# A change to a kernel

A Trainium2 kernel in raw Bass. Each change is traced through the code before it is run; then its result is given, and at the end why.

## The inputs

From the reference program:

~~~python
D_MODEL = 1024
BATCH = 1
SEQ = 1024
DEPTH = 2
GRID_W = 64
CTX_LEN = 256
N_EVEN = (DEPTH + 1) // 2
N_ODD = DEPTH // 2
D_FF = -(-(8 * D_MODEL) // (3 * 256)) * 256
NORM_EPS = 1e-6
D_HY = D_MODEL // 2
HY_ORDER = 2
HY_SHORT = 3
HY_EMB = 33
HY_BANDS = (HY_EMB - 1) // 2
HY_FILTER_ORDER = 64
HY_FAST_DECAY = 0.3
HY_SLOW_DECAY = 1.5
HY_TARGET = 1e-2
MLA_HEADS = 8
MLA_NOPE = 64
MLA_ROPE = 32
MLA_V = 64
MLA_Q_RANK = 384
MLA_KV_RANK = 256
MLA_SCALE = (MLA_NOPE + MLA_ROPE) ** -0.5
ROPE_AXIS = MLA_ROPE // 2
ROPE_BASE = 10000.0
Q_BLOCK = 128
EVEN_IN = (HY_ORDER + 1) * D_HY + MLA_Q_RANK + MLA_KV_RANK + MLA_ROPE
EVEN_MIX = D_HY + MLA_HEADS * MLA_V
D_RNN = 1280
RG_BLOCKS = 10
RG_BW = D_RNN // RG_BLOCKS
RG_CONV = 4
RG_C = 8.0
kernel_name = 'hybrid_hyena_mla_rglru_flow_block'
~~~

The reference program's inputs, by name, type and shape:

~~~text
x: float32 [1, 1024, 1024]
c: float32 [1, 1024]
ctx: float32 [1, 256, 1024]
c_ctx: float32 [1024]
ada_w: float32 [2, 1024, 6144]
ada_b: float32 [2, 6144]
norm1_g: float32 [2, 1024]
norm2_g: float32 [2, 1024]
ffn_w_in: float32 [2, 1024, 5632]
ffn_w_out: float32 [2, 2816, 1024]
ev_w_in: float32 [1, 1024, 2208]
hy_short_w: float32 [1, 3, 1536]
hy_short_b: float32 [1, 1536]
hy_w1: float32 [1, 33, 64]
hy_b1: float32 [1, 64]
hy_w2: float32 [1, 64, 64]
hy_b2: float32 [1, 64]
hy_w3: float32 [1, 64, 1024]
hy_freq: float32 [1, 64]
hy_bias: float32 [1, 2, 512]
mla_q_norm_g: float32 [1, 384]
mla_w_uq: float32 [1, 384, 768]
mla_kv_norm_g: float32 [1, 256]
mla_w_ukv: float32 [1, 256, 1024]
mla_qk_g_q: float32 [1, 96]
mla_qk_g_k: float32 [1, 96]
ev_w_out: float32 [1, 1024, 1024]
rg_w_in: float32 [1, 1024, 2560]
rg_conv_w: float32 [1, 4, 1280]
rg_conv_b: float32 [1, 1280]
rg_w_a: float32 [1, 2, 10, 128, 128]
rg_b_a: float32 [1, 2, 1280]
rg_w_x: float32 [1, 2, 10, 128, 128]
rg_b_x: float32 [1, 2, 1280]
rg_lambda: float32 [1, 2, 1280]
rg_w_out: float32 [1, 1280, 1024]
~~~

## The kernel

This version passes the check below. Parts that the changes do not touch are left out, as marked.

~~~python
import math
from contextlib import ExitStack, contextmanager
import numpy as np
import concourse.bass as bass
from concourse import mybir
F32 = mybir.dt.float32
F32R = mybir.dt.float32r
ACT = mybir.ActivationFunctionType
ALU = mybir.AluOpType
AX_X = mybir.AxisListType.X
P = 128
D = 1024
KT = D // P
LAT, CTX = 1024, 256
T = LAT + CTX
# ... lines 16 to 28 left out
D_RNN = 1280
RT = D_RNN // P
# ... lines 31 to 33 left out
BANK = 512
# ... lines 35 to 51 left out
SS0 = 2000
# ... lines 53 to 57 left out
R0 = H0 + 2 * KT * T
# ... lines 59 to 73 left out
        self.name, self.pairs, self.uses = name, pairs, uses
# ... lines 75 to 83 left out
    _p.w0, _p.a0, _p.last = _w, _a, _p is PHASES[-1]
# ... lines 85 to 100 left out
        before = self.n
# ... lines 102 to 114 left out
class Kernel:
    def __init__(self, nc, ctx, dram):
        self.nc, self.ctx, self.d, self.placed, self.past = nc, ctx, dram, {}, []
        self.bank = ctx.enter_context(nc.psum_tensor("bank", [P, 8, BANK], F32))
        self.acc = [self.bank[:, 3 * s:3 * s + 3, :].rearrange("p b n -> p (b n)") for s in range(2)]
        self.w = [self.at(f"w_raw{s}", W0 + s * WS, [P, WS]) for s in range(2)]
        self.w_hi = [self.at(f"w_hi{s}", S0 + 2 * s * WS, [P, WS], F32R) for s in range(2)]
        self.w_lo = [self.at(f"w_lo{s}", S0 + (2 * s + 1) * WS, [P, WS], F32R) for s in range(2)]
# ... lines 123 to 133 left out
        self.w_full = [self.sem(f"weights_landed{s}") for s in range(2)]
        self.split_hi = [self.sem(f"weights_hi{s}") for s in range(2)]
        self.split_lo = [self.sem(f"weights_lo{s}") for s in range(2)]
        self.half_done, self.hi_ready = self.sem("half_done"), self.sem("hi_ready")
        self.acc_full = [self.sem(f"sums_ready{s}") for s in range(2)]
        self.acc_free = [self.sem(f"sums_read{s}") for s in range(2)]
# ... lines 140 to 166 left out
        CH = D_HY // 2
# ... lines 168 to 178 left out
    def at(self, name, word, shape, dt=F32):
        key = (word, tuple(shape), str(dt))
        if key not in self.placed:
            self.placed[key] = self.nc.alloc_sbuf_tensor_at(name, shape, dt, offset=BASE + 4 * word)
        return self.placed[key]
# ... lines 184 to 196 left out
def load_pair(k, e, p):
    for s in range(2):
        e.dma_start(k.w[s][:, :], k.d["weights"][p, s]).then_inc(k.w_full[s], 16)
def load_next(k, e, p):
    for s in range(2):
        e.wait_ge(k.split_lo[s], p + 1)
        e.dma_start(k.w[s][:, :], k.d["weights"][p + 1, s]).then_inc(k.w_full[s], 16)
# ... lines 204 to 206 left out
def full(use):
    return use + 2
def split_hi(k, e, s, pair, sem, count):
    e.wait_ge(k.w_full[s], pair * 16 + 16)
    e.wait_ge(sem, count)
    e.activation(k.w_hi[s][:, :], k.w[s][:, :], ACT.Copy).then_inc(k.split_hi[s], 1)
def split_lo(k, e, s, pair):
    e.wait_ge(k.split_hi[s], pair + 1)
    e.tensor_tensor(k.w_lo[s][:, :], k.w[s][:, :], k.w_hi[s][:, :].bitcast(F32), ALU.subtract
                    ).then_inc(k.split_lo[s], 1)
def product(k, e, s, out, kt, rhs, tokens, at=0, stride=P, first=True, last=True, ready=None, base=0):
    for kk in range(kt):
        if ready:
            e.wait_ge(ready, base + kk + 1)
        hi, lo = rhs(kk)
        c1 = at + kk * stride
        passes = ((k.w_hi[s], hi), (k.w_hi[s], lo), (k.w_lo[s], hi))
        for n, (w, x) in enumerate(passes):
            for c, m in CHUNKS[tokens]:
                mm = e.matmul(out[:, c:c + m], w[:, c1:c1 + P], x[:, c:c + m],
                              start=(first and kk == 0 and n == 0), stop=(last and kk == kt - 1 and n == 2))
    return mm
FIRST_ORDER = [(kk, s) for kk in range(KT - 2) for s in range(2)] + [(kk, s) for s in range(2) for kk in (KT - 2, KT - 1)]
def first_pair(k, e, pair, use, rhs, tokens, base):
    for s in range(2):
        e.wait_ge(k.split_lo[s], pair + 1)
        e.wait_ge(k.acc_free[s], use + 1)
    for kk, s in FIRST_ORDER:
        if s == 0:
            e.wait_ge(k.hi_ready, base + kk + 1)
        hi, lo = rhs(kk)
        c1 = kk * P
        passes = ((k.w_hi[s], hi), (k.w_lo[s], hi), (k.w_hi[s], lo))
        for n, (w, x) in enumerate(passes):
            if s == 0 and n == 2:
                e.wait_ge(k.h_ready, base + kk + 1)
# ... lines 243 to 245 left out
        if kk == KT - 1:
            mm.then_inc(k.acc_full[s], 1)
def item(k, e, s, pair, use, rhs, tokens, ready=None, base=0):
    e.wait_ge(k.split_lo[s], pair + 1)
    e.wait_ge(k.acc_free[s], use + 1)
    product(k, e, s, k.acc[s], KT, rhs, tokens, ready=ready, base=base).then_inc(k.acc_full[s], 1)
NORM_TILES = [NT, NT, NT, LAT // P]
SPARE_FIRST, SPARE_AHEAD, SPARE_BEHIND = 36, 20, 10
def spare(k, e, count, bank=0):
    for _ in range(count):
        e.matmul(k.bank[:, bank, 0:P], k.ones[:, :], k.ident[:, :], start=True, stop=True)
def spare_ahead(k, e, ph):
    e.wait_ge(k.acc_free[0], ph.a0 + ph.uses + 1)
    spare(k, e, SPARE_AHEAD)
class Norm:
# ... lines 261 to 299 left out
    def apply(self, k, e):
        def low(kk):
            e.wait_ge(k.hi_ready, self.h_base + kk + 1)
            for who, a, b in self.people:
                ins = e.scalar_tensor_tensor(
                    out=k.h_lo[:, kk, a:b], in0=self.xr[:, kk % 2, a:b], scalar=k.coef_b(self.n, who, kk),
                    in1=k.h_hi[:, kk, a:b].bitcast(F32), op0=ALU.add, op1=ALU.subtract)
            ins.then_inc(k.h_ready, 1)
# ... lines 308 to 367 left out
        for half in range(2):
# ... lines 369 to 391 left out
        part = k.mods[:, :].rearrange("p (m w) -> p m w", w=2)[:, 0:ADA_FIRST, :]
# ... lines 393 to 407 left out
        for who, first, count in ((0, 0, LATE), (1, LATE, BOTH)):
# ... lines 409 to 411 left out
        for n, who, at in ((2, 0, 0), (2, 1, 0), (3, 0, 24)):
# ... lines 413 to 480 left out
def prologue(k):
# ... lines 482 to 507 left out
    with nc.Block() as block:
# ... lines 509 to 529 left out
        def _(e):
            for s in range(2):
                e.sem_inc(k.acc_free[s], 1)
                e.sem_inc(k.acc_full[s], 1)
# ... lines 534 to 631 left out
        def _(e):
# ... lines 633 to 638 left out
            e.sem_inc(k.sq_ready, KT)
            e.sem_inc(k.ss_done, KT)
    k.sqs += KT
FILTER_PASSES = [(order, half) for order in range(2) for half in range(2)]
# ... lines 643 to 653 left out
        at = [(b, kk) for kk in range(4, KT)] + [(b + 1, kk) for kk in (3, 4)]
        for m in range(tiles):
            events[at[m]].append(("tile", p, m))
        at = [(b + 2, kk) for kk in range(2, KT)] + [(b + 3, kk) for kk in (1, 2, 3)]
# ... lines 658 to 661 left out
def even_in(k):
# ... lines 663 to 667 left out
    CH = D_HY // 2
# ... lines 669 to 679 left out
    centre, done, steps_sem, stored = k.sem("tap1"), k.sem("conv3_done"), k.sem("conv3_steps"), k.sem("u_stored")
# ... lines 681 to 683 left out
    w0, a0 = ph.w0, ph.a0
# ... lines 685 to 688 left out
    TILES = [(t + c * NT // 2, min(2, NT // 2 - t)) for t in range(0, NT // 2, 2) for c in range(2)]
# ... lines 690 to 702 left out
    with nc.Block() as block:
# ... lines 704 to 717 left out
        def _(e):
            def filter_inputs(p):
                order, half = FILTER_PASSES[p]
                cols = slice(order * D_HY + half * CH, order * D_HY + (half + 1) * CH)
                e.dma_start(win[:, :, :], d["window"][:, :, half * CH:(half + 1) * CH]).then_inc(pass_landed, 16)
# ... lines 723 to 725 left out
            e.sem_inc(uc_free, 2)
# ... lines 727 to 729 left out
            for i in range(CONV):
                e.wait_ge(done, i + 1)
                e.dma_start(d["u"][i], uc[:, i % 2, :]).then_inc(stored, 16)
                e.wait_ge(stored, 16 * (i + 1))
                e.sem_inc(uc_free, 1)
# ... lines 735 to 740 left out
        def _(e):
            def tile(i):
                s, pair = i % 2, i // 2
                e.wait_ge(k.split_lo[s], w0 + pair + 1)
                e.wait_ge(k.acc_free[s], a0 + pair + 1)
                for kk in range(KT):
                    hi, lo = k.rhs_h(kk)
# ... lines 748 to 751 left out
                    if kk == KT - 1:
                        mm.then_inc(k.acc_full[s], 1)
# ... lines 754 to 764 left out
            def filter_tile(p, m):
                first, count = TILES[m]
# ... lines 767 to 793 left out
        def _(e):
            def copy_spectrum(p, g):
                order, half = FILTER_PASSES[p]
# ... lines 797 to 808 left out
            for i in range(ITEMS):
                s, pair = i % 2, i // 2
# ... lines 811 to 814 left out
                e.wait_ge(k.acc_full[s], full(a0 + pair))
# ... lines 816 to 819 left out
                elif i < CONV + LT:
# ... lines 821 to 825 left out
                    e.activation(lat[:, i - CONV, :], k.acc[s][:, 0:T], ACT.Copy).then_inc(k.acc_free[s], 1)
                else:
                    e.activation(rope[0:ROPE, :], k.acc[s][0:ROPE, 0:T], ACT.Copy).then_inc(k.acc_free[s], 1)
# ... lines 829 to 837 left out
        def _(e):
            steps = Steps(e, steps_sem)
            def weigh(p, m):
                first, count = TILES[m]
# ... lines 842 to 845 left out
            def butterflies(p):
# ... lines 847 to 855 left out
                e.sem_inc(xh_ready, 1)
                butterfly_lat(e, steps, hw[:, 0:M_LAT], xh, spec[:, 0:10])
                e.sem_inc(xh_ready, 1)
            def row_sums(n):
# ... lines 860 to 868 left out
                e.sem_inc(early_used, 1)
            norm.apply(k, e)
            for i in range(ITEMS):
                s, pair = i % 2, i // 2
                if pair + 1 < ph.pairs:
                    split_lo(k, e, s, w0 + pair + 1)
                if i < CONV:
                    e.wait_ge(centre, i + 1)
                    n = 0
                    for a, b in ((0, LAT), (LAT, T)):
                        for tap, lo, hi, sh in ((0, a + 1, b, -1), (2, a, b - 1, 1)):
# ... lines 880 to 885 left out
                            else:
                                ins.then_inc(k.acc_free[s], 1)
                    e.wait_ge(k.acc_free[s], a0 + pair + 2)
                    e.sem_inc(done, 1)
# ... lines 890 to 929 left out
def latents(k):
# ... lines 931 to 941 left out
    at = R0 + 8000
# ... lines 943 to 952 left out
    kr_full, kr_sq, kr_ms, kr_sd, kr_read, eps_set = (k.stage_sem("m_kr_" + n) for n in ("full", "sq", "ms", "sd", "read", "eps"))
# ... lines 954 to 974 left out
    with nc.Block() as block:
# ... lines 976 to 1036 left out
        def _(e):
# ... lines 1038 to 1047 left out
            def high(t):
                cols = slice(t * P, (t + 1) * P)
                e.activation(lat_hi[:, 0:LT, cols], lat[:, :, cols], ACT.Copy).then_inc(hi_done, 1)
# ... lines 1051 to 1085 left out
        def _(e):
            steps = Steps(e, steps_sem)
            def low(t):
                cols = slice(t * P, (t + 1) * P)
                e.wait_ge(hi_done, t + 1)
                e.tensor_tensor(lat_lo[:, 0:LT, cols], lat[:, :, cols], lat_hi[:, 0:LT, cols].bitcast(F32), ALU.subtract
                                ).then_inc(lo_done, 1)
# ... lines 1093 to 1108 left out
            e.sem_inc(kr_read, 1)
# ... lines 1110 to 1148 left out
def attention(k):
# ... lines 1150 to 1155 left out
    acc = k.at("a_psum", R0 + 5120, [P, 2, 2, BANK])
# ... lines 1157 to 1209 left out
    with nc.Block() as block:
# ... lines 1211 to 1220 left out
        def _(e):
            def high(h):
                if h >= 2:
                    e.wait_ge(slot_full, unit_slot[(h - 1) * UNITS - 1] + 1)
                e.tensor_copy(k_hi[h % 2][0:QD, :], kT[0:QD, h, :]).then_inc(hi_ready, 1)
                e.tensor_copy(q_hi[h % 2][0:QD, :], qT[0:QD, h, :]).then_inc(hi_ready, 1)
# ... lines 1227 to 1477 left out
def out_pass(k, e, s, kk, w, x, first=False, last=False, chunks=CHUNKS[T]):
    for c, m in chunks:
        mm = e.matmul(k.acc[s][:, c:c + m], w[s][:, kk * P:(kk + 1) * P], x[kk][:, c:c + m], start=first, stop=last)
    return mm
def out_ahead(k, e, yr_read, sums):
    ph = PH["ev_out"]
    for s in range(2):
        e.wait_ge(k.split_hi[s], ph.w0 + 1)
        e.wait_ge(k.acc_free[s], ph.a0 + 1)
# ... lines 1487 to 1490 left out
    for s in range(2):
        e.wait_ge(k.split_lo[s], ph.w0 + 1)
# ... lines 1493 to 1499 left out
def turn_pair(k, e, order, h, m, bank):
    CH = D_HY // 2
# ... lines 1502 to 1511 left out
def turn_early(k, e, n, maxima, count):
    if n < 3:
        e.wait_ge(k.hy_v_in, 16)
        e.wait_ge(maxima, count)
# ... lines 1516 to 1530 left out
def turn_sums(k, e, h, n, bank, minus):
    CH = D_HY // 2
# ... lines 1533 to 1570 left out
def first_butterfly(k, e, steps, h):
    e.wait_ge(k.zt_read, 4 * h + 4)
    butterfly_lat(e, steps, k.hy_zt[0][h], k.hy_xh[0][h], k.hy_bt[0][h])
    e.sem_inc(k.xh_ready, 1)
def hyena(k):
    nc, d = k.nc, k.d
    CH = D_HY // 2
# ... lines 1578 to 1600 left out
    minus, minus_ready = k.at("h_minus", SS0 + 4 * CH, [P, P]), k.stage_sem("y_minus")
# ... lines 1602 to 1617 left out
    with nc.Block() as block:
# ... lines 1619 to 1752 left out
        def _(e):
# ... lines 1754 to 1758 left out
            def product_terms(order, part, h, pos):
# ... lines 1760 to 1763 left out
                hr, hi = (table[:, 2 * pos + n, h * CH:(h + 1) * CH] for n in range(2))
# ... lines 1765 to 1773 left out
                e.tensor_tensor(t[:, 0, 1, :], z2[:, 0, :], hi, ALU.mult).then_inc(sp_read, 1)
# ... lines 1775 to 1827 left out
            def gated(order, part, h, src):
                t0, n = (0, LAT) if part == "lat" else (LAT, CTX)
                count = 4 * order + (h + 1 if part == "lat" else h + 3)
# ... lines 1831 to 1834 left out
                e.wait_ge(z_ready, count)
            def late_butterfly(h):
                e.wait_ge(zt_read, TURNS + SUM_PAIRS * (h + 1))
                butterfly_of_sums(e, steps, zt[1][h], xh[1][h], k.hy_bt[1][h])
                e.sem_inc(xh_ready, 1)
            for order in range(2):
# ... lines 1841 to 1846 left out
                for h in range(2):
                    e.wait_ge(zt_read, TURNS + LATE_TURNS + 1 + h if order else 9 + h)
                    butterfly_ctx(e, steps, zt_c[h], xh_c[h])
                    e.sem_inc(xh_ready, 1)
# ... lines 1851 to 1862 left out
                if order:
                    for s in range(2):
                        split_lo(k, e, s, PH["ev_out"].w0)
# ... lines 1866 to 1888 left out
def add_branch(k, e, s, m, gate, old, tokens):
    for n, (a, b) in enumerate(((0, LAT), (LAT, T))[:1 + (tokens > LAT)]):
        ins = e.scalar_tensor_tensor(out=k.x[:, m, a:b], in0=k.acc[s][:, a:b], scalar=gate(m, n),
                                     in1=old[:, m, a:b], op0=ALU.mult, op1=ALU.add)
    ins.then_inc(k.acc_free[s], 1)
def square_tile(k, e, s, m, use, base, sq, tokens):
    e.wait_ge(k.acc_free[s], use + 2)
    e.wait_ge(k.ss_done, base + m - 1)
    e.activation(sq[:, s, 0:tokens], k.x[:, m, 0:tokens], ACT.Square).then_inc(k.sq_ready, 1)
def sum_squares(k, e, cleared, base, sq, tokens):
    e.memset(k.ss[:, 0:tokens], 0.0).then_inc(cleared, 1)
    e.wait_ge(cleared, 1)
    for m in range(KT - 1):
        e.wait_ge(k.sq_ready, base + m + 1)
        e.tensor_tensor(k.ss[:, 0:tokens], k.ss[:, 0:tokens], sq[:, m % 2, 0:tokens], ALU.add).then_inc(k.ss_done, 1)
        e.wait_ge(k.ss_done, base + m + 1)
def last_square(k, e, base, sq, tokens):
    e.wait_ge(k.sq_ready, base + KT)
    e.wait_ge(k.ss_done, base + KT - 1)
    e.tensor_tensor(k.ss[:, 0:tokens], k.ss[:, 0:tokens], sq[:, (KT - 1) % 2, 0:tokens], ALU.add).then_inc(k.ss_done, 1)
def even_out(k):
    nc, d, ph = k.nc, k.d, PH["ev_out"]
    w0, a0 = ph.w0, ph.a0
    base = k.sqs
# ... lines 1913 to 1918 left out
    with nc.Block() as block:
        @block.sync
        def _(e):
            e.dma_start(k.x[:, 0:2, :], d["x"][:, 0:2, :]).then_inc(x_in, 16)
            load_next(k, e, w0)
# ... lines 1924 to 1926 left out
            with e.Fori(0, ph.pairs - 1) as i:
                load_next(k, e, i + (w0 + 1))
            e.wait_ge(x_in, 32)
        @block.tensor
        def _(e):
            def high(s, kk):
                e.wait_ge(k.ev_z_hi, EV_ORDER.index(kk) + 1)
                out_pass(k, e, s, kk, k.w_hi, k.ev_hi)
                out_pass(k, e, s, kk, k.w_lo, k.ev_hi)
            def low(s, kk):
                n = EV_ORDER.index(kk)
                e.wait_ge(k.ev_z_lo, n + 1)
                mm = out_pass(k, e, s, kk, k.w_hi, k.ev_lo, last=(n == KT - 1))
                if n == KT - 1:
                    mm.then_inc(k.acc_full[s], 1)
            low(0, 4)
            high(0, 2)
            low(0, 5)
            high(0, 3)
            low(0, 6)
            low(1, 4)
            low(0, 7)
            low(1, 5)
            low(0, 0)
            low(1, 6)
            low(0, 1)
            low(1, 7)
            low(0, 2)
            high(1, 2)
            low(0, 3)
            low(1, 0)
            low(1, 1)
            high(1, 3)
            low(1, 2)
            low(1, 3)
            with e.Fori(0, ph.pairs - 1) as i:
                for s in range(2):
                    item(k, e, s, i + (w0 + 1), i + (a0 + 1), lambda kk: (k.ev_hi[kk], k.ev_lo[kk]), T)
            spare_ahead(k, e, ph)
        @block.scalar
        def _(e):
            for kk in EV_ORDER[6:8]:
                e.activation(k.ev_hi[kk][:, :], source(kk), ACT.Copy).then_inc(k.ev_z_hi, 1)
            for i in range(ph.pairs):
                for s in range(2):
                    if i + s < ph.pairs:
                        split_hi(k, e, s, i + (w0 + 1), k.acc_full[s], full(i + a0))
                    square_tile(k, e, s, i * 2 + s, i + a0, base, sq, T)
                    e.dma_start(d["x_mid"][:, i * 2 + s, :], k.x[:, i * 2 + s, :]).then_inc(k.x_stored, 16)
        @block.vector
        def _(e):
# ... lines 1978 to 1981 left out
            for i in range(ph.pairs):
                for s in range(2):
                    if i + s < ph.pairs:
                        split_lo(k, e, s, i + (w0 + 1))
                    e.wait_ge(x_in, 32 if i else 16)
                    e.wait_ge(k.acc_full[s], full(i + a0))
                    add_branch(k, e, s, i * 2 + s, lambda m, n: rows[:, m, n:n + 1], k.x, T)
            last_square(k, e, base, sq, T)
        @block.gpsimd
        def _(e):
            sum_squares(k, e, cleared, base, sq, T)
# ... lines 1993 to 1999 left out
class Seven:
# ... lines 2001 to 2004 left out
    def __init__(self, k, layer):
        self.tokens = T if layer == 0 else LAT
        self.half = h = self.tokens // 2
# ... lines 2008 to 2020 left out
        at = R0 + room + 3 * WS
        self.s1 = k.at("s1_raw", at, [P, WS // 2])
        at += WS // 2
        part = lambda name, at: k.at(f"{name}{layer}", at, [P, self.banks, self.cols])
        self.u, self.c22, self.c21, self.sg = (part(name, at + n * h) for n, name in enumerate(("u", "c22", "c21", "sg")))
        whole = lambda name, at: k.at(f"{name}{layer}", at, [P, 2 * self.banks, self.cols])
        self.sg_whole, self.hid_whole = whole("sg_whole", at), whole("hid_whole", at + 2 * h)
# ... lines 2028 to 2044 left out
def ffn_by_seven(k, layer):
    nc, d, ph = k.nc, k.d, PH[f"ffn{layer}"]
    w0, a0, last = ph.w0, ph.a0, ph.last
    base = k.sqs
    f = Seven(k, layer)
    N, H, KH = f.tokens, f.half, f.kh
# ... lines 2051 to 2060 left out
    hid_hi, hid_lo = [pair[:, 0] for pair in tail_pair], [pair[:, 1] for pair in tail_pair]
# ... lines 2062 to 2067 left out
    s4 = [k.at(f"s4_{n}", at, [P, half_w]) for n, at in enumerate((SS0, SS0 + half_w, f.rr_at, f.rr_at + half_w))]
# ... lines 2069 to 2071 left out
    half = KT // 2
    sem = lambda name: (k.sem if last else k.stage_sem)(f"f{layer}_{name}")
# ... lines 2074 to 2086 left out
    ends = sem("stored" if last else "cleared")
# ... lines 2088 to 2125 left out
    if spread_rows:
        late = [k.at("ada_rows0", SS0, [P, D // 2]), k.c["rows"]]
        c_row = [k.at(f"c_row{n}", at, [P, D // 2]) for n, at in enumerate((SS0 + D // 2, f.rr_at))]
# ... lines 2129 to 2133 left out
    with nc.Block() as block:
        @block.sync
        def _(e):
            def load_a(s, n):
                if n:
                    e.wait_ge(s_lo_done, 7 * n + (0, -1)[s])
                else:
                    e.wait_ge(k.split_lo[s], s0)
                e.dma_start(k.w[s][:, :], d["weights"][s0 + n, s]).then_inc(k.w_full[s], 16)
# ... lines 2143 to 2174 left out
            def load_ahead(r, o, s):
# ... lines 2176 to 2178 left out
                e.dma_start(k.w[s][:, :], d["weights"][s0 + ahead_item(r, o), s]).then_inc(k.w_full[s], 16)
            def load_behind(r, o):
# ... lines 2181 to 2184 left out
                e.dma_start(k.w[s][:, :], d["weights"][s0 + behind_item(r, o), s]).then_inc(k.w_full[s], 16)
# ... lines 2186 to 2204 left out
            load_next(k, e, w0)
# ... lines 2206 to 2281 left out
            for i in range(KH):
                if i + 1 < KH or not last:
                    load_next(k, e, out_pair + i)
# ... lines 2285 to 2293 left out
        def _(e):
            def store_y(c, fresh, n, name, m, h, sem, count):
                src = {"sg": f.sg, "c21": f.c21, "c22": f.c22, "u": f.u}[name]
                place = d["y"][c, :, m, h * H:(h + 1) * H].rearrange("p (b n) -> p b n", b=f.banks)
                e.wait_ge(sem, count)
# ... lines 2299 to 2319 left out
            if not last:
                e.wait_ge(s_lo_done, behind(ROUNDS - 1, KH))
                sum_squares(k, e, ends, base, sq, N)
        @block.tensor
        def _(e):
            norm.tensor(k, e)
            def three(pieces, c1, s, hi, lo, r, ready=None):
                for n, (w, x) in enumerate(((k.w_hi[s], hi), (k.w_lo[s], hi), (k.w_hi[s], lo))):
                    if ready and n == 2:
                        e.wait_ge(*ready)
# ... lines 2330 to 2336 left out
            def plain_ahead():
                for s in range(2):
                    e.wait_ge(k.split_lo[s], w0 + 1)
                    e.wait_ge(k.acc_free[s], a0 + 1)
# ... lines 2341 to 2347 left out
            def plain_behind():
                for s, h, upper in ((0, 1, 0), (0, 1, 1), (1, 1, 0), (0, 0, 0), (0, 0, 1), (1, 1, 1), (1, 0, 0), (1, 0, 1)):
                    if (h, upper) == (1, 0):
                        e.wait_ge(k.split_lo[s], w0 + 2)
# ... lines 2352 to 2375 left out
            def pair(n, first=False):
# ... lines 2377 to 2437 left out
            pair(0, True)
            with e.Fori(0, LAST) as i:
                pair((i, 1))
# ... lines 2441 to 2446 left out
            for m in range(KT):
                s = m % 2
                e.wait_ge(k.split_lo[s], out_pair + m // 2 + 1)
                e.wait_ge(k.acc_free[s], a0 + m // 2 + 1)
                if m < 2:
                    e.wait_ge(gate, behind_gate(ROUNDS, 0) - 1 + m)
                product(k, e, s, k.acc[s], TAIL, rhs, N, ready=hid_lo_done if m == 0 else None).then_inc(k.acc_full[s], 1)
            if not last:
                spare_ahead(k, e, ph)
        @block.scalar
        def _(e):
# ... lines 2458 to 2483 left out
            def weights_hi(n, j, first=False):
# ... lines 2485 to 2488 left out
                if j in (0, 4, 5):
                    e.wait_ge(k.w_full[j == 5], of(n, 16, 16 * (s0 + 1)))
# ... lines 2491 to 2522 left out
            def slot_hi(r, o, j):
                e.wait_ge(p_done, slot_use(r, o, j))
                if j == 0:
                    e.wait_ge(k.w_full[0], 16 * (s0 + ahead_item(r, o) + 1))
                elif j in (4, 5):
                    e.wait_ge(k.w_full[o % 2], 16 * (s0 + behind_item(r, o) + 1))
# ... lines 2529 to 2544 left out
            split_hi(k, e, 1, w0, k.acc_full[1], a0 + 1)
# ... lines 2546 to 2553 left out
            split_hi(k, e, 0, w0 + 1, plain_full[0], 1)
            silu_plain(0)
            split_hi(k, e, 1, w0 + 1, plain_full[1], 1)
# ... lines 2557 to 2587 left out
            for r in range(ROUNDS):
# ... lines 2589 to 2598 left out
                for o in range(KH):
# ... lines 2600 to 2602 left out
                    if not fresh and o + 1 == KH:
                        for s in range(2):
                            e.wait_ge(s_hi_done, behind(r, KH))
                            e.sem_inc(k.split_hi[s], ALL)
                    for n in range(3):
# ... lines 2608 to 2613 left out
                        elif n == 0 and not fresh:
                            split_hi(k, e, 0, out_pair, p_done, behind(r, o) + 1)
# ... lines 2616 to 2620 left out
            split_hi(k, e, 1, out_pair, p_done, ahead(ROUNDS, 0))
            for m in range(KT):
                s, use = m % 2, a0 + m // 2
                if m + 2 < KT or (m == KT - 2 and not last):
                    split_hi(k, e, s, out_pair + m // 2 + 1, k.acc_full[s], full(use))
                if last:
                    e.wait_ge(k.acc_free[s], use + 2)
                    e.dma_start(d["out"][:, m, :], k.x[:, m, 0:LAT]).then_inc(ends, 16)
                else:
                    square_tile(k, e, s, m, use, base, sq, N)
            if last:
                e.wait_ge(ends, 16 * KT)
        @block.vector
        def _(e):
# ... lines 2635 to 2705 left out
            def outer_sums(n, first=False):
                for s in range(2):
                    e.wait_ge(k.w_full[s], of(n, 16, 16 * (s0 + 1)))
# ... lines 2709 to 2807 left out
            split_lo(k, e, 1, w0)
# ... lines 2809 to 2821 left out
            split_lo(k, e, 0, w0 + 1)
# ... lines 2823 to 2825 left out
            split_lo(k, e, 1, w0 + 1)
# ... lines 2827 to 2885 left out
            def first_sums(r, o):
                for s in range(2):
                    e.wait_ge(k.w_full[s], 16 * (s0 + ahead_item(r, o) + 1))
# ... lines 2889 to 2969 left out
            for s in range(2):
                e.wait_ge(s_lo_done, behind(ROUNDS - 1, KH))
                e.sem_inc(k.split_lo[s], ALL)
            split_lo(k, e, 0, out_pair)
            hidden_lo(2)
            split_lo(k, e, 1, out_pair)
            for m in range(KT):
                s, use = m % 2, a0 + m // 2
# ... lines 2978 to 2986 left out
                if m + 2 < KT or (m == KT - 2 and not last):
                    split_lo(k, e, s, out_pair + m // 2 + 1)
                e.wait_ge(y_added, 2 * m + 2)
                e.wait_ge(k.acc_full[s], full(use))
                add_branch(k, e, s, m, lambda m, n: rows[:, m, n:n + 1], k.x, N)
            if not last:
                last_square(k, e, base, sq, N)
    if not last:
        k.sqs += KT
def rg_lru(k):
    nc, d, ph = k.nc, k.d, PH["rg_in"]
    w0, a0 = ph.w0, ph.a0
    norm = Norm(k, 2)
    y = k.at("y", X0, [P, RT, LAT])
# ... lines 3001 to 3008 left out
    xc_hi, xc_lo = k.at("rg_xc_hi", R0 + 7 * T, [P, T], F32R), k.at("rg_xc_lo", SS0, [P, T], F32R)
    xc_hi_done, xc_lo_done, gw_hi_done, gw_lo_done = (k.sem("r_" + n) for n in ("xc_hi", "xc_lo", "gw_hi", "gw_lo"))
    centre, conv, gw_in, steps_sem = k.sem("r_centre"), k.sem("r_conv"), k.sem("r_gw"), k.sem("r_steps")
    decay, root, v_ready, y_done, gelu_done = (k.sem("r_" + n) for n in ("decay", "root", "v", "y", "gelu"))
# ... lines 3013 to 3015 left out
    third_full, third_free = k.sem("r_third_full"), k.sem("r_third_free")
# ... lines 3017 to 3022 left out
    exp_scale = k.rg_sp[:, 0:20].rearrange("p (n g) -> p n g", g=2)
    tanh_scale = k.rg_sp[:, 60:80].rearrange("p (n g) -> p n g", g=2)
    ph_out = PH["rg_out"]
    w1, a1, base, half = ph_out.w0, ph_out.a0, k.sqs, RT // 2
    x_in, cleared, y_hi_done, y_lo_done = k.sem("ro_x_in"), k.sem("ro_cleared"), k.sem("ro_y_hi"), k.sem("ro_y_ready")
    y_hi = k.at("y_hi", H0, [P, RT, LAT], F32R)
    y_lo = k.at("y_lo", H0 + RT * LAT, [P, RT, LAT], F32R)
# ... lines 3030 to 3040 stand in the diff
        def _(e):
            e.dma_start(d["x_kept"], k.x[:, :, 0:LAT]).then_inc(kept, 16)
            k.clear_past(e)
            e.dma_start(gw[:, :, :], d["rg_gw"][0]).then_inc(gw_in, 16)
            with e.Fori(0, RT - 1) as i:
                load_next(k, e, i + w0)
                e.wait_ge(gw_lo_done, i + 1)
# ... lines 3048 to 3056 stand in the diff
            e.dma_start(x_rest[:, 0:1, :], d["x_kept"][:, 1:2, :]).then_inc(x_in, 16)
            e.wait_ge(x_in, 32)
            e.dma_start(x_rest[:, 1:, :], d["x_kept"][:, 2:, :]).then_inc(x_in, 16)
            with e.Fori(0, ph_out.pairs - 2) as i:
                load_next(k, e, i + (w1 + 2))
# ... lines 3062 to 3081 stand in the diff
        def _(e):
            norm.tensor(k, e)
            def gate(i, g, out, chunks):
                for p, (w, x) in enumerate(((gw_hi, xc_hi), (gw_lo, xc_hi), (gw_hi, xc_lo))):
                    if p == 2 and g == 0:
                        e.wait_ge(xc_lo_done, i + 1)
                    for c, at, n in chunks:
                        mm = e.matmul(out[:, at:at + n], w[:, g, :], x[:, c:c + n], start=(p == 0), stop=(p == 2))
                return mm
            def gates_beside(i, s, g):
                e.wait_ge(k.acc_free[s], i * 2 + (a0 + 2))
                gate(i, g, k.acc[s], LATENT)
                gate(i, 2 * s, k.acc[s], context(2 * s))
                gate(i, 2 * s + 1, k.acc[s], context(2 * s + 1)).then_inc(k.acc_full[s], 1)
            def gate_products(i, first):
                e.wait_ge(gw_lo_done, i + 1)
                e.wait_ge(xc_hi_done, i + 1)
                if not first:
                    e.wait_ge(third_free, i * 2)
                gate(i, 0, third, LATENT).then_inc(third_full, 1)
                gates_beside(i, 0, 1)
                gates_beside(i, 1, 2)
                e.wait_ge(third_free, i * 2 + 1)
                gate(i, 3, third, LATENT).then_inc(third_full, 1)
            first_pair(k, e, w0, a0, k.rhs_h, (T, LAT), norm.h_base)
            gate_products(0, True)
            with e.Fori(0, RT - 1) as b:
# ... lines 3109 to 3144 stand in the diff
                        e.wait_ge(k.split_lo[h], i * 2 + (w1 + 2 + s + 1))
# ... lines 3146 to 3152 stand in the diff
        def _(e):
            split_hi(k, e, 1, w0, k.acc_full[1], a0 + 1)
            norm.scalar(k, e)
            e.wait_ge(kept, 16)
            e.sem_inc(y_done, 1)
            e.sem_inc(mixed, 1)
            def branches(i, first):
                e.wait_ge(k.acc_full[0], full(i * 2 + a0))
                e.activation(xc[:, :], k.acc[0][:, 0:T], ACT.Identity, scale=taps[:, i, 2:3],
                             bias=k.rg_b[:, bass.ds(i, 1)]).then_inc(centre, 1)
                split_hi(k, e, 0, i + (w0 + 1), k.acc_full[0], full(i * 2 + a0))
                e.wait_ge(gw_in, i * 16 + 16)
                if not first:
                    e.wait_ge(third_full, i * 2)
                e.activation(gw_hi[:, :, :], gw[:, :, :], ACT.Copy).then_inc(gw_hi_done, 1)
                e.wait_ge(conv, i + 1)
                e.activation(xc_hi[:, :], xc[:, :], ACT.Copy).then_inc(xc_hi_done, 1)
                e.activation(k.cc[:, 0:1], k.ones[:, 0:1], ACT.Gelu_apprx_tanh).then_inc(gelu_done, 1)
                e.wait_ge(k.acc_full[1], full(i * 2 + a0))
# ... lines 3172 to 3177 stand in the diff
                    return e.activation(rg[:, g, t0:t0 + n], src, ACT.Sigmoid, bias=bias_now[:, g:g + 1])
                def read_beside(s, g):
                    e.wait_ge(k.acc_full[s], full(i * 2 + (a0 + 1)))
                    read(g, k.acc[s][:, 0:LAT], 0, LAT).then_inc(part_read, 1)
                    read(2 * s, k.acc[s][:, LAT:LAT + CTX], LAT, CTX).then_inc(part_read, 1)
                    read(2 * s + 1, k.acc[s][:, LAT + CTX:LAT + 2 * CTX], LAT, CTX).then_inc(k.acc_free[s], 1)
                e.wait_ge(bias_ready, i + 1)
                e.wait_ge(third_full, i * 2 + 1)
                read(0, third, 0, LAT).then_inc(third_free, 1)
                read_beside(0, 1)
                read_beside(1, 2)
                e.wait_ge(third_full, i * 2 + 2)
                read(3, third, 0, LAT).then_inc(third_free, 1)
                for s in range(2):
                    e.wait_ge(k.acc_free[s], i * 2 + (a0 + 3))
                e.wait_ge(third_free, i * 2 + 2)
                e.wait_ge(part_read, i * 4 + 4)
# ... lines 3195 to 3200 stand in the diff
                    e.activation(th[:, dr, :], rg[:, 2 * dr, :], ACT.Tanh, scale=tanh_scale[:, i, dr:dr + 1]).then_inc(acts, 1)
                e.wait_ge(acts, i * 4 + 4)
                for dr in range(2):
                    e.activation(rg[:, 2 * dr, :], a[:, dr, :], ACT.Square).then_inc(decay, 1)
                for dr in range(2):
                    e.wait_ge(v_ready, i * 2 + (dr + 1))
                    e.activation(th[:, dr, :], th[:, dr, :], ACT.Sqrt).then_inc(root, 1)
                if more:
                    e.wait_ge(gated, i + 1)
                    branches(i + 1, False)
            branches(0, True)
# ... lines 3212 to 3222 stand in the diff
                    split_hi(k, e, 0, w1 + t + 1, k.half_done, t)
                    if t < KT - 1:
                        split_hi(k, e, 1, w1 + t + 1, k.acc_full[s], full(use))
                square_tile(k, e, s, t, use, base, sq, LAT)
                e.dma_start(d["x_mid"][:, t, 0:LAT], k.x[:, t, 0:LAT]).then_inc(k.x_stored, 16)
        @block.vector
        def _(e):
            steps = Steps(e, steps_sem)
            split_lo(k, e, 1, w0)
            norm.vector(k, e)
            def convolution(i):
                e.wait_ge(centre, i + 1)
                n = 0
                for tap, sh in ((0, -2), (1, -1), (3, 1)):
                    for lo0, hi0 in ((0, LAT), (LAT, T)):
                        lo, hi = lo0 + max(0, -sh), hi0 - max(0, sh)
                        ins = e.scalar_tensor_tensor(out=xc[:, lo:hi], in0=k.acc[0][:, lo + sh:hi + sh],
                                                     scalar=taps[:, i, tap:tap + 1], in1=xc[:, lo:hi],
# ... lines 3241 to 3244 left out
                        else:
                            ins.then_inc(k.acc_free[0], 1)
                steps.settle()
                e.wait_ge(k.acc_free[0], i * 2 + (a0 + 2))
                e.sem_inc(conv, 1)
            def low_half(b):
                e.wait_ge(y_hi_done, b + 1)
                e.tensor_tensor(y_lo[:, b, :], y[:, b, :], y_hi[:, b, :].bitcast(F32), ALU.subtract).then_inc(y_lo_done, 1)
            def block_of(i, more):
# ... lines 3254 to 3256 left out
                e.sem_inc(gated, 1)
                if more:
                    split_lo(k, e, 1, i + (w0 + 1))
                else:
                    for b in range(EARLY_LOW):
                        low_half(b)
# ... lines 3263 to 3269 left out
                e.sem_inc(mixed, 1)
                if more:
                    convolution(i + 1)
                    halves(i + 1)
                    split_lo(k, e, 0, i + (w0 + 2))
# ... lines 3275 to 3280 left out
                e.sem_inc(y_done, 1)
            def halves(i):
                e.wait_ge(gw_hi_done, i + 1)
                e.tensor_tensor(gw_lo[:, :, :], gw[:, :, :], gw_hi[:, :, :].bitcast(F32), ALU.subtract).then_inc(gw_lo_done, 1)
                e.wait_ge(xc_hi_done, i + 1)
                e.tensor_tensor(xc_lo[:, :], xc[:, :], xc_hi[:, :].bitcast(F32), ALU.subtract).then_inc(xc_lo_done, 1)
            convolution(0)
            halves(0)
            split_lo(k, e, 0, w0 + 1)
# ... lines 3290 to 3301 stand in the diff
                        split_lo(k, e, 1, w1 + t + 1)
                e.wait_ge(x_in, min(16 * (t + 1), 48))
                e.wait_ge(k.acc_full[s], full(use))
                e.scalar_tensor_tensor(out=k.x[:, t, 0:LAT], in0=k.acc[s][:, 0:LAT], scalar=rows[:, t, 0:1], in1=old(t),
                                       op0=ALU.mult, op1=ALU.add).then_inc(k.acc_free[s], 1)
            last_square(k, e, base, sq, LAT)
    k.release_past()
# ... lines 3309 to 3338 left out
def _filter_constants():
    zs, wins = [], []
    for length, n in ((LAT, N_LAT), (CTX, N_CTX)):
# ... lines 3342 to 3346 left out
        half = length // 2
        dist = np.abs(kk - half) / np.float32(max(half, 1))
# ... lines 3349 to 3365 left out
    kk, mm = w.shape
# ... lines 3367 to 3370 left out
    first = HT - 3 - ROUNDS * KT
# ... lines 3372 to 3382 left out
def layout(inp):
# ... lines 3384 to 3397 left out
    ri = a["rg_w_in"][0].reshape(KT, P, 2, RT, P)
    ri = ri[:, :, ::-1].transpose(3, 2, 1, 0, 4).reshape(RT, 2, P, WS)
    ro = a["rg_w_out"][0].reshape(2, RT // 2, P, KT, P)
    ro = ro.transpose(3, 0, 2, 1, 4).reshape(KT, 2, P, RT // 2 * P)
    ro = np.concatenate([ro, np.zeros((KT, 2, P, WS - RT // 2 * P), np.float32)], axis=-1)
    o["weights"] = np.ascontiguousarray(np.concatenate([
        _tiles(ev).reshape(9, 2, P, WS), _tiles(a["ev_w_out"][0]).reshape(4, 2, P, WS), _ffn(a, 0), ri, ro, _ffn(a, 1)]))
    assert len(o["weights"]) == ALL_PAIRS
# ... lines 3406 to 3417 left out
    o["rg_w"] = np.ascontiguousarray(a["rg_conv_w"][0].T.reshape(RT, P, 4).transpose(1, 0, 2).reshape(P, 40))
    o["rg_b"] = _columns(a["rg_conv_b"][0])
    gw = np.stack([a["rg_w_a"][0], a["rg_w_x"][0]], axis=1)
    o["rg_gw"] = np.ascontiguousarray(gw.transpose(2, 3, 0, 1, 4)).reshape(RT, P, 4, P)
    gb = np.stack([a["rg_b_a"][0], a["rg_b_x"][0]], axis=1).reshape(2, 2, RT, P)
    o["rg_ba"] = np.ascontiguousarray(gb.transpose(3, 2, 0, 1)).reshape(P, 40)
    o["rg_lam"] = np.ascontiguousarray(a["rg_lambda"][0].reshape(2, RT, P).transpose(2, 1, 0)).reshape(P, 20)
# ... lines 3425 to 3454 left out
~~~

## The check

Each version is built for the chip and then run in the instruction-level simulator with its race detector on. The run must end, and the outputs must be finite and agree with the reference within bounds. A version can fail by a data race, a semaphore race, a deadlock, NaN or inf, wrong values, a read of memory that it has not written, or a refusal by the build. The simulator fills memory that was never written with NaN and refuses most reads of bytes that still belong to an earlier tile.

## Change 1, to the kernel above

~~~diff
--- before.py
+++ after.py
@@ -3030,11 +3030,10 @@
     x_first = k.at("x_first", R0 + 8 * T, [P, 1, LAT])
     x_rest = k.at("x_rest", R0, [P, KT - 1, LAT])
     sq = k.at("sq_rg", R0 + KT * LAT, [P, 2, LAT])
-    wb_hi = k.at("wb_hi", SS0, [P, 2, half * P], F32R)
-    wb_lo = k.at("wb_lo", R0 + 9 * T, [P, 2, half * P], F32R)
+    wb = k.at("wb", SS0, [P, 2, half * P])
     assert 2 * half * P <= T and w1 == w0 + RT and a1 == a0 + 2 * RT
     rows = gate_rows(k, 1, 2)
-    EARLY_LOW = 2
+    EARLY_LOW, LOW_AHEAD = 2, 8
     old = lambda t: x_first[:, 0, :] if t == 0 else x_rest[:, t - 1, :]
     with nc.Block() as block:
         @block.sync
@@ -3048,9 +3047,14 @@
                 e.dma_start(gw[:, :, :], d["rg_gw"][i + 1]).then_inc(gw_in, 16)
             load_next(k, e, w0 + RT - 1)
             e.wait_ge(kept, 16)
-            load_next(k, e, w1)
+            e.wait_ge(third_full, 2 * RT)
+            for h in range(2):
+                e.wait_ge(k.w_full[h], w1 * 16 + 16)
+                e.dma_start(wb[:, h, :], d["weights"][w1 + 1, h][:, 0:half * P]).then_inc(k.w_full[h], 16)
             e.wait_ge(gated, RT)
             e.dma_start(x_first[:, :, :], d["x_kept"][:, 0:1, :]).then_inc(x_in, 16)
+            for h in range(2):
+                e.wait_ge(k.w_full[h], w1 * 16 + 32)
             load_next(k, e, w1 + 1)
             e.wait_ge(x_in, 16)
             e.wait_ge(y_done, RT + 1)
@@ -3062,20 +3066,11 @@
             e.wait_ge(x_in, 48)
         @block.gpsimd
         def _(e):
-            def halve(h, pair, hi, lo):
-                e.wait_ge(k.w_full[h], pair * 16 + 16)
-                e.tensor_copy(hi, k.w[h][:, 0:half * P]).then_inc(k.split_hi[h], 1)
-                e.wait_ge(k.split_hi[h], pair + 1)
-                e.tensor_tensor(lo, k.w[h][:, 0:half * P], hi.bitcast(F32), ALU.subtract).then_inc(k.split_lo[h], 1)
-            e.wait_ge(k.acc_full[1], full((RT - 1) * 2 + a0))
-            halve(1, w1, k.w_hi[1][:, 0:half * P], k.w_lo[1][:, 0:half * P])
-            for b in range(RT - 1):
-                e.wait_ge(y_done, b + 2)
-                e.tensor_copy(y_hi[:, b, :], y[:, b, :]).then_inc(y_hi_done, 1)
-            e.wait_ge(k.acc_free[1], a1 + 1)
-            e.wait_ge(third_free, 2 * RT)
-            for h in range(2):
-                halve(h, w1 + 1, wb_hi[:, h, :], wb_lo[:, h, :])
+            for h, done, count in ((0, k.half_done, 1), (1, k.acc_full[0], full(a1))):
+                e.wait_ge(done, count)
+                for _ in range(2):
+                    e.sem_inc(k.split_hi[h], 1)
+                    e.sem_inc(k.split_lo[h], 1)
             e.wait_ge(k.acc_full[1], full(a1))
             sum_squares(k, e, cleared, base, sq, LAT)
         @block.tensor
@@ -3109,36 +3104,24 @@
                 item(k, e, 0, b + (w0 + 1), b * 2 + (a0 + 2), k.rhs_h, T)
                 item(k, e, 1, b + (w0 + 1), b * 2 + (a0 + 2), k.rhs_h, LAT)
                 gate_products(b + 1, False)
-            weights = (((k.w_hi[0], k.w_lo[0]), (k.w_hi[1], k.w_lo[1])),
-                       ((wb_hi[:, 0, :], wb_lo[:, 0, :]), (wb_hi[:, 1, :], wb_lo[:, 1, :])))
-            def one(t, b, part, x, first=False, last=False):
-                w, at = weights[t][b // half][part], b % half * P
+            def whole(t, b):
+                w = wb[:, b // half, :] if t else k.w[b // half]
                 for c, n in CHUNKS[LAT]:
-                    mm = e.matmul(k.acc[t][:, c:c + n], w[:, at:at + P], x[:, b, c:c + n], start=first, stop=last)
+                    mm = e.matmul(k.acc[t][:, c:c + n], w[:, b % half * P:(b % half + 1) * P], y[:, b, c:c + n],
+                                  start=(b == 0), stop=(b == RT - 1))
                 return mm
-            def high(t, b):
-                e.wait_ge(y_hi_done, b + 1)
-                one(t, b, 0, y_hi, first=(b == 0))
-                one(t, b, 1, y_hi)
-            def low(t, b):
-                e.wait_ge(y_lo_done, b + 1)
-                return one(t, b, 0, y_lo, last=(b == RT - 1))
             for t in range(2):
                 e.wait_ge(k.acc_free[t], a1 + 1)
                 for b in range(RT - 1):
                     if b % half == 0:
-                        e.wait_ge(k.split_lo[b // half], w1 + t + 1)
-                    high(t, b)
+                        e.wait_ge(k.w_full[b // half], (w1 + t) * 16 + 16)
+                    e.wait_ge(y_done, b + 2)
+                    mm = whole(t, b)
+                    if t == 0 and b == half - 1:
+                        mm.then_inc(k.half_done, 1)
             for t in range(2):
-                for b in range(half):
-                    mm = low(t, b)
-                if t == 0:
-                    mm.then_inc(k.half_done, 1)
-            for t in range(2):
-                for b in range(half, RT - 1):
-                    low(t, b)
-                high(t, RT - 1)
-                low(t, RT - 1).then_inc(k.acc_full[t], 1)
+                e.wait_ge(y_done, RT + 1)
+                whole(t, RT - 1).then_inc(k.acc_full[t], 1)
             with e.Fori(0, KT // 2 - 1) as i:
                 for s in range(2):
                     for h in range(2):
@@ -3146,7 +3129,7 @@
                         if h == 0:
                             e.wait_ge(k.acc_free[s], i + (a1 + 2))
                         rhs = lambda kk: (y_hi[:, h * half + kk, :], y_lo[:, h * half + kk, :])
-                        product(k, e, h, k.acc[s], half, rhs, LAT, first=(h == 0), last=(h == 1)
+                        product(k, e, h, k.acc[s], half, rhs, LAT, first=(h == 0), last=(h == 1), ready=y_lo_done, base=h * half
                                 ).then_inc(k.acc_full[s] if h else k.half_done, 1)
             spare_ahead(k, e, ph_out)
         @block.scalar
@@ -3172,6 +3155,9 @@
                 e.activation(y[:, i, :], k.acc[1][:, 0:LAT], ACT.Gelu_apprx_tanh).then_inc(k.acc_free[1], 1)
                 e.activation(bias_now, bias[:, i, :], ACT.Copy).then_inc(bias_ready, 1)
                 e.activation(k.cc[:, 1:2], k.ones[:, 0:1], ACT.Sigmoid).then_inc(sigmoid_ready, 1)
+            def cast(b):
+                e.wait_ge(y_done, b + 2)
+                e.activation(y_hi[:, b, :], y[:, b, :], ACT.Copy).then_inc(y_hi_done, 1)
             def gates(i, more):
                 e.wait_ge(mixed, i + 1)
                 def read(g, src, t0, n):
@@ -3195,6 +3181,9 @@
                 e.sem_inc(sig, 1)
                 if more:
                     split_hi(k, e, 1, i + (w0 + 1), k.acc_full[1], i * 2 + (a0 + 3))
+                else:
+                    for b in range(EARLY_LOW):
+                        cast(b)
                 e.wait_ge(y_done, i + 1)
                 for dr in range(2):
                     e.activation(a[:, dr, :], rg[:, 2 * dr, :], ACT.Exp, scale=exp_scale[:, i, dr:dr + 1]).then_inc(acts, 1)
@@ -3212,11 +3201,11 @@
             with e.Fori(0, RT - 1) as i:
                 gates(i, True)
             gates(RT - 1, False)
-            e.wait_ge(y_done, RT + 1)
-            e.wait_ge(y_hi_done, RT - 1)
-            e.activation(y_hi[:, RT - 1, :], y[:, RT - 1, :], ACT.Copy).then_inc(y_hi_done, 1)
-            split_hi(k, e, 0, w1 + 2, k.half_done, 1)
-            split_hi(k, e, 1, w1 + 2, k.acc_full[0], full(a1))
+            for b in range(EARLY_LOW, RT - 1):
+                cast(b)
+            split_hi(k, e, 0, w1 + 2, k.acc_full[0], full((RT - 1) * 2 + a0))
+            cast(RT - 1)
+            split_hi(k, e, 1, w1 + 2, k.acc_full[1], full((RT - 1) * 2 + a0))
             for t in range(KT):
                 s, use = t % 2, a1 + t // 2
                 if t >= 2:
@@ -3290,12 +3279,15 @@
             with steps.loop(RT - 1, 14) as i:
                 block_of(i, True)
             block_of(RT - 1, False)
-            for b in range(EARLY_LOW, RT):
+            split_lo(k, e, 0, w1 + 2)
+            for b in range(EARLY_LOW, LOW_AHEAD):
                 low_half(b)
-            split_lo(k, e, 0, w1 + 2)
-            split_lo(k, e, 1, w1 + 2)
             for t in range(KT):
                 s, use = t % 2, a1 + t // 2
+                if t == 1:
+                    for b in range(LOW_AHEAD, RT):
+                        low_half(b)
+                    split_lo(k, e, 1, w1 + 2)
                 if t >= 2:
                     split_lo(k, e, 0, w1 + t + 1)
                     if t < KT - 1:
~~~

### Trace

1. Hunks in order.
 - Allocation: `wb_hi` and `wb_lo` go, and `wb` (raw F32, 1280 words) stands at `SS0`. `LOW_AHEAD` is new.
 - Sync: pair w1+1 lands in `wb` on `w_full[h]`. `load_next(k, e, w1)` is gone and `load_next(k, e, w1 + 1)` stays.
 - Gpsimd: `halve` and the casts go. Bare increments of `split_hi[h]` and `split_lo[h]` come, two of each per h.
 - Tensor: tiles 0 and 1 multiply raw `k.w`/`wb` by raw `y`. `half_done` moves to t=0, b=4.
 - Tensor loop: `ready=y_lo_done, base=h * half`.
 - Scalar: `cast(b)` fills `y_hi`, and the gates of `split_hi(..., w1 + 2)` change.
 - Vector: `split_lo(0, w1+2)` moves ahead of the `low_half` calls. Blocks 8 and 9 and `split_lo(1, w1+2)` move to t=1.

2. Is `wb` at `SS0` free when its DMA writes? `xc_lo` lies there and is read by pass p=2 of each gate. `third_full` rises twice per block, the second time on gate 3, the last of its block, so 2*RT = 20 is the last gate of block 9. Matmuls complete in program order (the Trainium skill's TensorE page), so every `xc_lo` read is done. The later `sum_squares` still waits `acc_full[1] >= full(a1)`, after the last `wb` read. Closed by `e.wait_ge(third_full, 2 * RT)`.

3. `w_full[h]` counts. The load of pair w1 gives w1*16+16. Sync waits for that before the `wb` DMA, then waits w1*16+32 before `load_next(w1+1)`. No two of these DMAs share the semaphore in flight, and tensor's `(w1 + t) * 16 + 16` names the right load. These counts agree.

4. New matmul operands: F32 weights and F32 `y` from SBUF into PSUM, with both operands of one dtype. For `wb` the slice is 640 columns, at most (4+1)*128 = 640. `start` comes at b=0 and `stop` at b=9, and tiles 0 and 1 use different PSUM banks (`acc[0]`, `acc[1]`). No illegal operand appears.

5. Does `y_hi` overwrite `h` too early? `y_hi` starts at `H0`, where `rhs_h` lives. Gpsimd used to wait `acc_full[1] >= full((RT-1)*2+a0)`. Scalar now casts in `gates(9, False)`, after `branches(9)`, which contains `e.wait_ge(k.acc_full[1], full(i * 2 + a0))` with i=9. The last item's reads are over. `y_lo` follows through `y_hi_done`.

6. `y` at `X0` may lie under `k.x` (the line placing `k.x` is left out). If so, x tile 0 covers words 0..1023, which is `y[0]`. Its write waits `acc_full[0]`, raised after `whole(0, 9)`, and `whole(1, 0..8)` was issued earlier. Only `whole(1, 9)` can still run, reading `y[9]`. Tile 1 would cover `y[1]` and `y[2]`, and by then `low_half(9)` has run and `acc_full[1]` has been waited for. No overlap remains.

7. Slot 0 split counts. Tensor's `first_pair` needs `split_lo[0] >= w0+1`, so `split_hi[0]` and `split_lo[0]` enter at w0+1, pair w0 having been split in the previous phase.
 - `branches(i)` runs `split_hi(k, e, 0, i + (w0 + 1), ...)` for i = 0..9. First trip: pair w0+1, count w0+2. Trip i=4: count w0+6. Trip i=9: pair w0+10 = w1, count w1+1.
 - Vector runs `split_lo(k, e, 0, w0 + 1)` and then `i + (w0 + 2)` for i = 0..8. The last is pair w0+10 = w1, so `split_lo[0]` = w1+1.

 Slot 1 differs. `gates` splits `i + (w0 + 1)` only for i = 0..8, ending with pair w1-1, so both counts are w1. This matches the removed gpsimd code, which halved slot 1 for w1 and w1+1 but slot 0 for w1+1 only. Neither `branches` nor `block_of` has lost its slot 0 split in the diff.

8. Do two increments per slot fit? Gpsimd runs `for _ in range(2)` for h=0 as well as h=1. For h=1 the counts go w1 to w1+2, correct. For h=0 they go w1+1 to w1+3, one too many. The passing code had w1+2 here.

9. Who is misled? Vector's `split_lo(k, e, 0, w1 + 2)` waits `split_hi[0] >= w1+3`. That was meant to be scalar's activation, but gpsimd reaches w1+3 alone once `half_done >= 1`. Scalar's `split_hi(0, w1+2)` would make it w1+4. `split_lo` has no `w_full` wait of its own, so vector may read `k.w[0]` and `k.w_hi[0]` with nothing ordering it after:
 - the DMA of pair w1+2 into `k.w[0]`, issued when `split_lo[0] >= w1+2`;
 - scalar's activation writing `k.w_hi[0]`, which stands behind casts 2..8 and `w_full[0]`.

10. Could another wait rescue it? Before that call vector runs `block_of(9, False)`, whose printed waits include `y_hi_done` 1 and 2 through `low_half`. Those casts precede scalar's split. Nothing printed there concerns `w_full[0]` at pair w1+2. No ordering closes it.

11. Downstream, tensor's loop waits `split_lo[0] >= w1+3` at i=0, s=0. Gpsimd's two increments already give w1+3, so this wait no longer proves vector's `w_lo[0]` write. Each later slot 0 wait is one early, including `load_next`.

12. Semaphore order is also damaged. Gpsimd's first `split_lo[0]` increment can release the DMA and then scalar's `split_hi[0]` increment before gpsimd's second `split_hi[0]` one. The w1+3 wait can thus be met by different increments. Tensor also no longer waits `split_lo[0] >= w1+1`, and b=4 needs only `y_done >= 6`, so vector's split of pair w1 is not visibly ordered before gpsimd's increments.

13. Hang check. Scalar's `split_hi(0, w1+2)` needs the load, which needs gpsimd, which needs `half_done` at b=4 with `y_done` 6. `cast(9)` needs `y_done` 11 from `block_of(9)`, which needs only casts 0 and 1. Overcounts only release waits, so no cycle appears.

14. Weighing: the extra slot 0 increment leaves vector's reads of `k.w[0]` and `k.w_hi[0]` unordered with the DMA and scalar writes, whatever the timing. A semaphore-race report from step 12 is the near alternative, and wrong values would lie behind both. The forecast is a data race on the slot 0 weight buffers.

Verdict before the run: it fails with a data race (chance of passing: 4 in 100).

### Result

The version failed with a semaphore race.

~~~text
SemaphoreRace: DVE (I-18204) waits for semaphore $102 weights_hi0 >= 64, which can be met by Pool (I-16968) (incremented it to 63), Pool (I-16970) (incremented it to 64) and also by Pool (I-16968) (incremented it to 63), Activation (I-17896) (incremented it to 65): on hardware the wait may pass after either.
~~~

## Trying a fix

Steps 7 to 9 found this: with w1 = 61, `weights_hi0` stands at 62, Pool makes it 63 and 64, and Activation 65 instead of 64. Slot 0 needs one Pool increment. Step 12 adds that Pool's must follow DVE's split of pair w1, so `split_lo[0] >= w1 + 1` is also awaited.

~~~diff
--- before.py
+++ after.py
@@ -3067,7 +3067,8 @@
         @block.gpsimd
         def _(e):
+            e.wait_ge(k.split_lo[0], w1 + 1)
             for h, done, count in ((0, k.half_done, 1), (1, k.acc_full[0], full(a1))):
                 e.wait_ge(done, count)
-                for _ in range(2):
+                for _ in range(h + 1):
                     e.sem_inc(k.split_hi[h], 1)
                     e.sem_inc(k.split_lo[h], 1)
~~~

Slot 0 now goes w1+1, w1+2 by Pool, then w1+3 by Activation, whose load waits for Pool; slot 1 keeps two. The new wait also orders DVE's read of pair w1 before the reload. It needs only DVE's last looped block, which needs nothing from Pool, so no cycle appears. The remaining risk is a second fault in left-out lines or in the reused memory; a pass is more likely. Chance of passing: 85 in 100.

The patched version failed with a data race.

~~~text
RaceCondition: Single-core race (core 0)
WRITE(x_55) without proper synchronization with prior op READ(y_16824) which is DVE instruction #2260, but this WRITE is only synchronized with DVE instructions through #2258.
Prior Instruction I-18205 : DVE TensorTensor wait:S[ro_y_hi]>=3 out=[dt.float32r@y_lo_16833_set+2048:[[10240, 128], [1, 1024]]] in=[dt.float32@y_16824_set+2048:[[10240, 128], [1, 1024]], dt.float32@y_hi_16832_set+2048:[[10240, 128], [1, 1024]]] op=AluOpType.subtract  update:S[ro_y_ready]++1
[cut]
~~~

### A second try, on top of the first

The semaphore race is gone; the data race it hid now shows. DVE #2260 is `low_half(2)`: it reads `y[:, 2, :]`, words 2048 to 3071. The message cuts the writer; likely it is DVE's sum at t=1, whose tile of `x` would cover words 1280 to 2303 if `k.x` also starts at `X0`. The removed `low(t, b)` made tensor await `y_lo_done`, so `acc_full` told DVE that its own reads had ended. The new tiles await only `y_done`, which proves DVE's work up to `block_of(9, False)`, hence #2258. Steps 6 and 9 took program order as enough. Before t=1's write, DVE must wait for `y_lo_done`. At t=0 only `y[0]` is covered, read before that `y_done`; from t=2 the loop's `ready=y_lo_done` covers it.

~~~diff
--- before.py
+++ after.py
@@ -3290,4 +3290,5 @@
                         low_half(b)
                     split_lo(k, e, 1, w1 + 2)
+                    e.wait_ge(y_lo_done, RT)
                 if t >= 2:
                     split_lo(k, e, 0, w1 + t + 1)
~~~

All ten `low_half` calls stand before the wait and only they raise `y_lo_done`, so count RT = 10 is reached and proves that every DVE read of `y` has ended before tile 1 of `x` is written. No other engine needs that write in order to complete them, so no cycle is added. The remaining risk is the cut writer being another one, or a further overlap in left-out placements; a pass is likelier. Chance of passing: 84 in 100.

The patched version passed the check.

The run confirms both tries together, though not on a chip. The second try's wait is the only line between its pass and the race before it, so the run bears that wait out; Pool's wait was never tested apart from the loop's new bound. "must follow DVE's split" is false: sync's `split_lo[0] >= w1 + 2` already needs DVE's increment, so Pool's extra wait only adds order. In "Steps 6 and 9 took program order as enough", only step 6 did. That `k.x` starts at `X0` is a guess at a left-out line. If it holds, tile 1 covers only `y[1]` and `y[2]`, and count 3 would be enough; RT asks for more than the fault needs.

## Why change 1 failed

A wait must not be reachable through either of two increments that nothing orders; the message supplies this rule. Before the change `halve` touched slot 0 once and slot 1 twice, so the surplus could not arise.

The second fault has another rule: between two DVE compute instructions too, the check asks that a write over bytes that the earlier one read have a semaphore path from that read, or an explicit drain between them. Before the change it ran through `low(t, b)` and `acc_full`.

A chip is harmed too by the first fault (not run): `split_lo` has no `w_full` wait, so vector can read `k.w[0]` and `k.w_hi[0]` before or during their refill, and tensor's slot 0 waits open one count early. Whether the second fault harms a chip is not shown: DVE's queue is in order, and other DVE instructions stand between `low_half(2)` and the write at t=1.

The trace in hindsight. Steps 7, 8 and 12 found the first cause. Step 14 went wrong: "The forecast is a data race on the slot 0 weight buffers". It assumed that the memory consequence would be reported ahead of the semaphore fault. Step 12 already had two unordered increments that meet one wait, which is a semaphore race by itself.

Step 6 also closed too lightly: "`low_half(9)` has run" is issue order, and neither `acc_full` count of tiles 0 and 1 still implies `y_lo_done` beyond 2. The first try's run reported a data race on `y` for this, and the patched version, which waits for `y_lo_done` before tile 1 is written, passed.

Step 12's remark that vector's split of pair w1 is not visibly ordered before Pool's increments is not in either message. With one increment by Pool it needs no cure: sync's wait for w1+2 on `split_lo[0]` counts both vector's increment and Pool's, so the reload follows vector's split in either order.

To carry over. When bare increments replace split work on two slots, count each slot's semaphore separately up to that point. Where a surplus lets two unordered increments meet one wait, forecast the semaphore race too, not only the buffer race that follows from it. Where a consumer stops waiting for a semaphore, look for the memory reuse that relied on that wait, within one engine too.
